# A change to a kernel

A Trainium2 kernel in Tile. Each change is traced through the code before it is run; then its result is given, and at the end why.

## The reference

~~~python
import numpy as np
def setup_inputs():
    m, k, n = 4096, 4096, 4096
    return {
        "a": np.random.randn(m, k).astype(np.float32),
        "b": np.random.randn(k, n).astype(np.float32),
        "bias": np.random.randn(n).astype(np.float32),
    }
def reference(a: np.ndarray, b: np.ndarray, bias: np.ndarray) -> np.ndarray:
    return np.tanh(np.matmul(a, b) + bias)
import numpy as _np_drawn
_drawn = setup_inputs
def setup_inputs():
    _np_drawn.random.seed(43460892)
    return _drawn()
~~~

## The kernel

This version passes the check below. Parts that the changes do not touch are left out, as marked.

~~~python
import heapq
from bisect import bisect_left, insort
from contextlib import ExitStack
import concourse.bass as bass
import concourse.tile as tile
from concourse import mybir
from concourse._compat import with_exitstack
from concourse.bass import ds
P = 128
QP = 32
NB = 512
NH = NB // 2
NCW = 2 * NB
T = 16
TB = 4
TP = T // 2
G = 2
WARM = 11
fp32 = mybir.dt.float32
fp16 = mybir.dt.float16
# ... lines 21 to 27 stand in the diff
ORDER = ((2, 3, 4, 5, 6, 7), (7, 6, 0, 5, 1, 4, 3, 2), (2, 0, 1, 3, 4, 5, 6, 7), (7, 6, 5, 4, 3, 2, 1, 0))
# ... lines 29 to 38 stand in the diff
    (0, 3, 3, 3, 3, 3, 3, 3),
)
BASIS = ("a11", "a12", "a22", "s2")
STORED = BASIS + ("s1", "s3", "s4")
Q_ORDER = (0, 2, 1, 3)
class Buf:
    def __init__(self, name, shape, dtype=fp16, cls="big", atoms=1):
        self.name, self.shape, self.dtype, self.cls = name, shape, dtype, cls
        self.atoms = range(atoms)
        self.writer, self.readers = {}, {}
        self.users = 0
        self.place = self.tile = None
# ... lines 51 to 56 stand in the diff
        self.atoms = range(2)
        self.writer, self.readers = {}, {}
        self.pe, self.rest = None, set()
        self.make = self.tile = None
    def __getitem__(self, key):
        if self.tile is None:
            self.tile = self.make(self.index)
        return self.tile[key]
class Op:
    __slots__ = (
        "n", "eng", "dur", "lag", "emit", "preds", "succs", "bufs", "nbytes", "hw", "soft", "early", "lead", "reach",
        "due", "left", "start", "done", "ready",
    )
class Plan:
    LATE = 0.1
    FAR = 50.0
    def __init__(self):
        self.ops = []
        self.bufs = []
        self.last_pe = None
    def buf(self, *args, **kw):
        buf = Buf(*args, **kw)
        self.bufs.append(buf)
        return buf
    def add(self, eng, dur, emit, reads=(), writes=(), nbytes=0, hw=True, soft=None, early=0.0, lead=0.0, reach=1e9, after=None, rate=None):
        op = Op()
        op.n, op.eng, op.dur, op.emit = len(self.ops), eng, dur, emit
        op.nbytes, op.hw, op.soft, op.early, op.lead = nbytes, hw, soft, early, lead
        op.reach = reach
        op.lag = 2.0 + nbytes / (rate or (375e3 if hw else 325e3)) if nbytes else self.LATE
        preds, seen = set(), {}
        for group, writing in ((reads, False), (writes, True)):
            for access in group:
                buf, atoms = access if isinstance(access, tuple) else (access, access.atoms)
                if isinstance(buf, Bank):
                    if eng == "PE":
                        preds |= buf.rest
                        buf.rest = set()
                        buf.pe = op
                        buf.writer, buf.readers = {}, {}
                        continue
                    if buf.pe:
                        preds.add(buf.pe)
                    buf.rest.add(op)
                else:
                    seen[buf] = True
                for i in atoms:
                    if i in buf.writer:
                        preds.add(buf.writer[i])
                    if writing:
                        preds.update(buf.readers.get(i, ()))
                        buf.writer[i], buf.readers[i] = op, []
                    else:
                        buf.readers.setdefault(i, []).append(op)
        if after:
            preds.add(after)
        preds.discard(op)
        op.bufs = [b for b in seen if b.cls]
        for b in op.bufs:
            b.users += 1
        if eng == "PE":
            if self.last_pe:
                preds.add(self.last_pe)
            self.last_pe = op
        op.preds = preds
        op.succs = []
        for p in sorted(preds, key=lambda p: p.n):
            p.succs.append(op)
        self.ops.append(op)
        return op
    def lag_between(self, p, s):
        return 0.0 if p.eng == s.eng and not p.nbytes else p.lag
    def rank(self):
        for op in reversed(self.ops):
            op.due = min(
                (s.due - self.lag_between(op, s) for s in op.succs), default=0.0
            ) - op.dur - (4.0 if op.nbytes else 0.0) - op.lead
        for op in self.ops:
            if op.soft is not None:
                after = max((p.due + p.dur + self.lag_between(p, op) for p in op.preds), default=op.due)
                op.due = min(op.due, after + op.soft)
        for op in self.ops:
            for b in op.bufs:
# ... lines 140 to 147 stand in the diff
                insort(queue[b.cls], b.order)
        ready = {e: [] for e in ("PE", "DVE", "ACT", "POOL", "SP")}
        busy = dict.fromkeys(ready, 0.0)
        pipes = ([], [])
        clock = [0.0, 0]
        events = [(0.0, -1, 0)]
        for op in self.ops:
            op.left = len(op.preds)
            op.ready = 0.0
            if not op.left:
                insort(ready[op.eng], (op.due, op.n))
# ... lines 159 to 172 stand in the diff
            live = [p for p in pipes if p]
            for p in live:
                p[0][0] -= (now - clock[0]) / len(live)
            clock[0] = now
            ended = False
            for p in live:
                while p and p[0][0] < 1e-6:
                    op = p.pop(0)[1]
                    op.done = now + 2.0
                    heapq.heappush(events, (op.done, op.n, 1))
# ... lines 183 to 190 left out
        while events:
            now = events[0][0]
            while events and events[0][0] <= now + 1e-9:
# ... lines 194 to 196 left out
                    next_flow(now)
                elif kind == 4:
                    op = self.ops[n]
                    flow(now)
                    pipes[op.hw].append([op.lag - 2.0, op])
                    next_flow(now)
                elif kind == 1:
                    op = self.ops[n]
                    done += 1
# ... lines 206 to 212 stand in the diff
                            if not s.left:
                                heapq.heappush(events, (now, s.n, 2))
                elif kind == 2:
                    op = self.ops[n]
                    insort(ready[op.eng], (op.due, op.n))
            for eng, waiting in ready.items():
                if busy[eng] > now + 1e-9:
                    continue
                for i, (_, n) in enumerate(waiting):
                    op = self.ops[n]
                    if not fits(op):
                        continue
# ... lines 225 to 231 stand in the diff
                        at_pe[0] = op.due
                    end = now + op.dur
                    busy[eng] = end
                    heapq.heappush(events, (end, -1, 0))
                    if op.nbytes:
                        heapq.heappush(events, (end, n, 4))
                        break
                    op.done = end + op.lag
                    heapq.heappush(events, (op.done, n, 1))
                    for s in op.succs:
                        s.ready = max(s.ready, end if s.eng == eng else op.done)
                        s.left -= 1
                        if not s.left:
                            heapq.heappush(events, (s.ready, s.n, 2))
                    break
        assert done == len(self.ops), (done, len(self.ops))
# ... lines 248 to 256 left out
):
    nc = tc.nc
    M, K = a.shape
    K2, N = b.shape
    assert (M, K, K2, N) == (4096, 4096, 4096, 4096)
    NC = N // NCW
    NP = M // (2 * P)
    KQ = K // 4
    singles = ctx.enter_context(tc.tile_pool(name="singles", bufs=1))
    places = ctx.enter_context(tc.tile_pool(name="places", bufs=1))
    psum = ctx.enter_context(tc.tile_pool(name="psum", bufs=1, space=bass.MemoryType.PSUM))
    dram = ctx.enter_context(tc.tile_pool(name="dram", bufs=1, space=bass.MemoryType.DRAM))
    ctx.enter_context(tc.manual_schedule())
    plan = Plan()
    add, new = plan.add, plan.buf
    def fixed(name, shape, dtype):
        buf = Buf(name, shape, dtype, cls=None)
        buf.tile = singles.tile(shape, dtype, name=name)
# ... lines 275 to 277 left out
    banks = [Bank(i) for i in range(8)]
    for bank in banks:
        bank.make = bank_tile
    scratch = []
    for i in range(NP):
        buf = Buf(f"scratch_{i}", None, cls=None, atoms=len(STORED))
        buf.tile = dram.tile([P, len(STORED), T, P], fp16, name=f"scratch_{i}")
        scratch.append(buf)
    states = []
    for i in range(NP // 2):
        buf = Buf(f"state_{i}", None, cls=None)
        buf.tile = dram.tile([P, 2, NB], fp32, name=f"state_{i}")
        states.append(buf)
    zeros = fixed("zeros", [P, NB], fp16)
    ident = fixed("ident", [P, P], fp16)
    LO, HI = ds(0, NH), ds(NH, NH)
    HALF = (LO, HI)
    def dve(n, emit, reads, writes, wide=False, **kw):
        add("DVE", 0.15 + n / (960 if wide else 1900), emit, reads, writes, **kw)
    def act(n, emit, reads, writes, **kw):
        add("ACT", 0.17 + n / 1200, emit, reads, writes, **kw)
    def tt(o, x, y, op, n, reads, writes, wide=True, **kw):
        dve(n, lambda: nc.vector.tensor_tensor(out=o(), in0=x(), in1=y(), op=op), reads, writes, wide, **kw)
    def copy(o, x, n, reads, writes, **kw):
        act(n, lambda: nc.scalar.copy(o(), x()), reads, writes, **kw)
    def at(buf, *key):
        key = key if len(key) > 1 else key[0] if key else slice(None)
        return lambda: buf[key]
    ALL = slice(None)
    def store(o, row, col, n):
        add(
            "SP", 0.34,
            lambda: nc.sync.dma_start(out=out[ds(row * P, P), ds(col, n)], in_=o[ALL]),
            (o,), (), nbytes=P * n * 4, soft=1.0,
        )
    def finish(src, row, col):
        o = new("o", [P, NB], fp32, "out")
        act(NB, lambda: nc.scalar.activation(o[ALL], src[ALL], TANH), (src,), (o,), soft=2.0)
        store(o, row, col, NB)
    stored, whole = set(), set()
    def transpose(dst, src, h=1, t0=0):
# ... lines 319 to 322 left out
        for t, n, order in split:
# ... lines 324 to 329 left out
    def load_rows(tl, srcs, nbytes, rate=325e3):
        def emit():
            for q in Q_ORDER:
                src, key = srcs(q)
                nc.gpsimd.dma_start(out=tl[(ds(q * QP, QP), *key)], in_=src)
        add("POOL", 4 * 0.55, emit, (), (tl,), nbytes=nbytes, hw=False, rate=rate)
    def natural(pair, kept):
        s = {}
        for name in ("a11", "a22", "a21", "a12"):
            r, h = int(name[1]) - 1, int(name[2]) - 1
            tl = new("nat", [P, 4, T * QP])
            s[name] = new(name, [P, T, P], atoms=2)
            def srcs(q, r=r, h=h):
                src = a[ds((2 * pair + r) * P, P), ds(q * KQ + h * T * QP, T * QP)]
# ... lines 344 to 376 left out
    def asum(s, name, x, y, op, over=None):
# ... lines 378 to 398 left out
    def b_atoms(t0, nt, half=None):
        return [2 * t + j for t in range(t0, t0 + nt) for j in ((0, 1) if half is None else (half,))]
    def load_b(dst, c, blk, h, j, t0=0, nt=TB, early=0.0):
        dx, dt = (1, QP) if h or blk else (TB, 1)
        off = b.offset + (h * T * QP + blk * TB * QP + t0 * dt) * N + c * NCW + j * NB
        def emit():
            if nt == 1:
                src = bass.AP(tensor=b.tensor, offset=off, ap=[[KQ * N, 4], [dx * N, QP], [1, NB]])
                nc.gpsimd.dma_start(out=dst[ALL, t0, ALL], in_=src)
                return
            for q in Q_ORDER:
                src = bass.AP(
# ... lines 411 to 413 left out
        add(
            "POOL", 0.55 * (1 if nt == 1 else 4), emit, (), ((dst, b_atoms(t0, nt)),),
            nbytes=nt * P * NB * 4, hw=False, early=early,
        )
    def raw_b(bop, c, name, blk, early=0.0):
        bop[name, blk] = new(name, [P, TB, NB], atoms=BATOMS)
        load_b(bop[name, blk], c, blk, int(name[1]) - 1, int(name[2]) - 1, early=early)
    def bsum(bop, name, blk, early=0.0):
        x, y = {"t1": ("b12", "b11"), "t2": ("b22", "t1"), "t3": ("b22", "b12"), "t4": ("b21", "t2")}[name]
        x, y = bop[x, blk], bop[y, blk]
        bop[name, blk] = bop["b12", blk] if name == "t3" else new(name, [P, TB, NB], atoms=BATOMS)
        tt(at(bop[name, blk]), at(x), at(y), SUB, TB * NB, (x, y), (bop[name, blk],), wide=False, early=early)
    def bsums(bop, blk, early=0.0):
        for name in ("t1", "t2", "t3", "t4"):
            bsum(bop, name, blk, early)
    def fine_right(bop, name, keep_raw=False, early=0.0):
        fine = {}
        tiles = [new(f"{k}{name}", [P, TP, NH], atoms=2) for k in ("f1", "f2", "f4", "f3")[:3 + keep_raw]]
        for i in range(2):
            top, low = bop[name, i], bop[name, 2 + i]
            t1, t2, t4 = tiles[:3]
            part = ds(i * TB, TB)
            ha, hb = b_atoms(0, TB, 0), b_atoms(0, TB, 1)
            def sub(o, x, y):
                (ob, ok, oa), (xb, xk, xa), (yb, yk, ya) = o, x, y
                tt(
                    at(ob, *ok), at(xb, *xk), at(yb, *yk), SUB, TB * NH,
                    ((xb, xa), (yb, ya)), ((ob, oa),), wide=False, early=early,
                )
            q11, q12 = (top, (ALL, ALL, LO), ha), (top, (ALL, ALL, HI), hb)
            q21, q22 = (low, (ALL, ALL, LO), ha), (low, (ALL, ALL, HI), hb)
            f1, f2, f4 = ((tl, (ALL, part, ALL), (i,)) for tl in (t1, t2, t4))
            f3 = (tiles[3], (ALL, part, ALL), (i,)) if keep_raw else q12
            sub(f1, q12, q11)
            sub(f2, q22, f1)
            sub(f3, q22, q12)
            sub(f4, q21, f2)
            for p, (tl, key, atoms) in {
                "p1": q11, "p2": q21, "p3": q22, "p7": f3, "p5": f1, "p6": f2, "p4": f4,
            }.items():
                fine[p, i] = (tl, i * TB if tl in tiles else 0, key[2], atoms)
        return fine
    def product(bank, left, right, t0, nt, start=False):
        for k in range(t0, t0 + nt, TB):
            rb = right[k // TB]
            def emit(k=k, rb=rb):
                for t in range(TB):
                    nc.tensor.matmul(
                        bank[ALL], left[ALL, k + t, ALL], rb[ALL, t, ALL],
                        start=start and k == t0 and t == 0, stop=k + t == t0 + nt - 1,
                        skip_group_check=True,
                    )
            add("PE", TB * 0.2158, emit, ((left, left.atoms), rb), (bank,))
    def fine_product(bank, half, left, right, p):
        buf, at_ = left[p]
# ... lines 469 to 477 left out
    D, Z, I, C = ([banks[i] for i in two] for two in ((2, 3), (0, 1), (6, 7), (4, 5)))
    def fine(pq, bop, right, name, left, const, filler):
        left = fine_left(pq, left)
        al, be = I
# ... lines 482 to 500 left out
        def place(w):
# ... lines 502 to 504 left out
        o, w, buf, atom = place("d")
# ... lines 506 to 528 left out
    def load_bias(c):
        k = {}
        k["b1"] = new("bias", [P, 2, NB], fp32, atoms=2)
        src = bias[ds(c * NCW, NCW)]
# ... lines 533 to 552 left out
    def work(duo, name, s, part=None, last=True):
        d, c, k, bop, pair = duo, duo.c, duo.k, duo.bop, duo.pairs[s]
        left, right, bank = {
# ... lines 556 to 558 left out
        bank = bank[s]
# ... lines 560 to 567 left out
        product(bank, a_[left], [bop.get((right, i)) for i in range(4)], t0, nt, start)
# ... lines 569 to 591 left out
        elif name == "P4":
            if part == 0:
                box, low = d.box[s], d.low
# ... lines 595 to 598 left out
    def after_p1(d, s, part):
        if d.x == 0:
            src, atom = (d.k["b1"], 0) if part != 1 else (d.box[s], 0)
            tt(at(D[s]), at(D[s]), at(src, ALL, atom), ADD, NB, (D[s], (src, (atom,))), (D[s],))
        copy(at(Z[s]), at(D[s]), NB, (D[s],), (Z[s],))
    def after_p6(d, s, part):
# ... lines 605 to 607 left out
        else:
            src, atom = (d.k["b1"], 1) if part != 1 else (d.box[s], 1)
# ... lines 610 to 635 left out
    def both(d, *names, part=None):
        for name in names:
            for s in range(2):
                work(d, name, s, part)
    def run_duo(d, before):
        d.p7, d.p5, d.u, d.wait = [None] * 2, [None] * 2, [None] * 2, [False] * 2
        d.as11, d.aside = {}, {}
        def fill():
            if before:
                before()
        def tail(*names):
            if d.last:
                for name, s in names:
                    work(d, name, s)
                for name, s in (("P3", 0), ("P4", 0), ("P3", 1), ("P4", 1)):
                    work(d, name, s)
                return None
            for name, s in (*names, ("P3", 0), ("P4", 0), ("P4", 1)):
                work(d, name, s)
            return lambda: work(d, "P3", 1)
        if d.parts:
            d.x = 0
            fill()
            d.box = [new("box", [P, 2, NB], fp32, atoms=2) for _ in range(2)]
            d.low = new("low", [P, 2, NB], fp32, atoms=2)
            both(d, "P1", "P7", "P6", "P2", "P5", "P4", part=0)
            d.u = [None] * 2
            both(d, "P1", "P7", "P6", "P2", "P5", part=1)
            work(d, "P3", 0, 1)
            work(d, "P4", 0, 1)
            work(d, "P4", 1, 1)
            return lambda: work(d, "P3", 1, 1)
        if d.x == 0:
            both(d, "P1")
            fill()
            both(d, "P7", "P6", "P5")
            return tail(("P2", 0), ("P2", 1))
        fine(d.a, d.bop, d.right["P1"], "P1", "a11", edge(d.k, 0), fill)
        for s in range(2):
            after_p1(d, s, None)
        if d.x == 1:
            both(d, "P7", "P6", "P5")
            return tail(("P2", 0), ("P2", 1))
        if d.x == 2:
            d.p7 = fine(d.a, d.bop, d.right["P7"], "P7", "s3", None, lambda: work(d, "P6", 0))
            lift(d, 0, None)
            work(d, "P6", 1)
            both(d, "P5")
            return tail(("P2", 0), ("P2", 1))
        d.p5 = [None] * 2
        d.p5 = fine(d.a, d.bop, d.right["P5"], "P5", "s1", edge(d.k, 1), lambda: p6_early(d, 0))
        finish_p6(d, 0)
        work(d, "P2", 0)
        d.p7 = fine(d.a, d.bop, d.right["P7"], "P7", "s3", None, lambda: work(d, "P6", 1))
        for s in range(2):
            lift(d, s, None)
        return tail(("P2", 1))
    def p6_early(d, s):
        product(Z[s], d.a[s]["s2"], [d.bop["t2", i] for i in range(4)], 0, T)
    def finish_p6(d, s):
        after_p6(d, s, None)
    class Fine:
        def __init__(self, pq, name, right, const=None):
            self.left, self.right = fine_left(pq, name), right
            self.al, self.be = self.here = next_banks()
            self.const = const or (at(zeros, ALL, LO), at(zeros), (zeros,))
        def run(self, bank, half, p):
            fine_product(bank, half, self.left, self.right, p)
        def head(self):
            al, be = self.al, self.be
            pre_al, pre_be, deps = self.const
            copy(at(al, ALL, HI), pre_al, NH, deps, ((al, (1,)),))
            copy(at(be), pre_be, NB, deps, (be,))
            u = new("u", [P, NH], fp32, "half")
            s = new("s", [P, NH], fp32, "half")
            self.run(al, 1, "p1")
            copy(at(al, ALL, LO), at(al, ALL, HI), NH, ((al, (1,)),), ((al, (0,)),))
            self.run(be, 0, "p5")
            self.run(be, 1, "p7")
            copy(at(s), at(be, ALL, HI), NH, ((be, (1,)),), (s,))
            self.run(al, 1, "p6")
            self.run(al, 0, "p2")
            copy(at(u), at(al, ALL, HI), NH, ((al, (1,)),), (u,))
            tt(at(al, ALL, HI), at(be, ALL, LO), at(u), ADD, NH, ((be, (0,)), u), ((al, (1,)),))
            tt(at(be, ALL, LO), at(u), at(s), ADD, NH, (u, s), ((be, (0,)),))
            tt(at(be, ALL, HI), at(al, ALL, HI), at(s), ADD, NH, ((al, (1,)), s), ((be, (1,)),))
        def tail(self):
# ... lines 723 to 737 stand in the diff
            self.run(1)
    ring = [0]
# ... lines 740 to 750 stand in the diff
            i = STORED.index(name)
            s[name] = new(name, [P, T, P], atoms=2)
            add(
                "SP", 0.34,
                lambda i=i, dst=s[name]: nc.sync.dma_start(out=dst[ALL], in_=scratch[pair][ALL, i, ALL, ALL]),
                ((scratch[pair], (i,)),), (s[name],), nbytes=P * T * P * 2, reach=REACH,
            )
        return s
    def natural_rows(pair, r, s):
        pq = [s.setdefault(f"a{r + 1}{h + 1}", new(f"a{r + 1}{h + 1}", [P, T, P], atoms=2)) for h in range(2)]
        for u in range(2):
            tl = new("nat", [P, 2, 2 * T * QP])
            def srcs(q, u=u):
                src = a[ds((2 * pair + r) * P + u * 2 * QP, 2 * QP), ds(q * KQ, KQ)]
                return src.rearrange("(mb p) k -> p mb k", p=QP), ()
            load_rows(tl, srcs, P * T * P * 4, 362e3)
            for h, dst in enumerate(pq):
                def emit(dst=dst, tl=tl, u=u, h=h):
                    transpose(dst[ALL, ALL, ds(u * 2 * QP, 2 * QP)], tl[ALL, ALL, ds(h * T * QP, T * QP)], h)
                add("DVE", turn_time(1024, h), emit, (tl,), ((dst, (u,)),), soft=SOFT)
    def upper(pair):
        if pair in stored:
            return fetch(("a11", "a12"), pair)
        s = {}
        natural_rows(pair, 0, s)
        keep(pair, s, ("a11", "a12"))
        return s
    def others(c, pair):
        if pair in whole:
            return fetch(("s3", "s2", "s1", "a22", "s4"), pair)
        if pair in stored:
            s = fetch(("a22", "s2", "a11", "a12"), pair)
            asum(s, "s3", "a22", "s2", SUB)
            asum(s, "s1", "s2", "a11", ADD, over="a11")
        else:
            s = fetch(("a11", "a12"), pair)
            natural_rows(pair, 1, s)
            asum(s, "s1", "a21", "a22", ADD)
            asum(s, "s3", "a11", "a21", SUB, over="a21")
            asum(s, "s2", "s1", "a11", SUB, over="a11")
            keep(pair, s, ("a22", "s2"))
            stored.add(pair)
        asum(s, "s4", "a12", "s2", SUB, over="a12")
        if c < NC - 1 and (pair in SUMS or c > 1):
# ... lines 795 to 852 stand in the diff
                st = new("st", [P, 2, NB], fp32, atoms=2)
                add(
                    "SP", 0.34,
                    lambda st=st, duo=duo: nc.sync.dma_start(out=st[ALL], in_=states[duo][ALL]),
                    (states[duo],), (st,), nbytes=P * NCW * 4, reach=REACH,
# ... lines 858 to 894 stand in the diff
    swapped = [(m, j) for m in (1, 0, 3, 2) for j in range(2)]
    H1 = (2, 0, 1, 3)
    g0, g1 = range(4), range(4, 8)
    def mb(m, j):
        return banks[2 * (m % 4) + j]
    for m in range(8):
        for h in range(2):
            aq[m, h] = new(f"o{m}{h}", [P, T, P], atoms=4)
    dve(NB, lambda: nc.vector.memset(zeros[ALL], 0.0), (), (zeros,))
# ... lines 904 to 908 left out
    add("PE", WARM * 0.2158, warm, (zeros,), (banks[0],))
    first = new("first", [P, 4, 4, TB * QP], atoms=4)
    for m in g0:
        src = a[ds(m * P, P), :].rearrange("p (q k) -> p q k", q=4)[:, :, ds(0, TB * QP)]
        add(
            "POOL", 0.55, lambda m=m, src=src: nc.gpsimd.dma_start(out=first[ALL, m], in_=src),
            (), ((first, (m,)),), nbytes=P * 4 * TB * QP * 4, hw=False,
        )
    add(
        "POOL", 0.5,
        lambda: nc.gpsimd.affine_select(
            out=ident[ALL], in_=ident[ALL], compare_op=mybir.AluOpType.is_equal, fill=0.0,
# ... lines 921 to 924 left out
    def raw(name, blk, split=False):
        bop[name, blk] = new(name, [P, TB, NB], atoms=BATOMS)
# ... lines 927 to 929 left out
    for t in range(TB):
        for name in ("b11", "b12"):
            if t == 0:
                bop[name, 0] = new(name, [P, TB, NB], atoms=BATOMS)
# ... lines 934 to 937 left out
    for blk in H1:
        raw("b21", blk)
        raw("b22", blk)
    def land(m, k0, nk, nrow):
        h, t0 = divmod(k0, T)
        tl = new("land", [P, 4 * nrow, nk * QP])
        def srcs(q):
            src = a[ds(m * P, nrow * P), ds(q * KQ + h * T * QP + t0 * QP, nk * QP)]
            return src.rearrange("(mb p) k -> p mb k", p=QP), ()
        load_rows(tl, srcs, nrow * P * nk * P * 4)
        for r in range(nrow):
            def emit(r=r):
                transpose(aq[m + r, h][ALL, ds(t0, nk), ALL], tl[ALL, ds(4 * r, 4), ALL], h, t0)
            add(
                "DVE", turn_time(P * nk, h, t0), emit, (tl,),
# ... lines 953 to 961 left out
    for m in (5, 4, 7, 6, 1, 0, 3, 2):
        land(m, T, T, 1)
    def right(kt, j):
        h, t = divmod(kt, T)
        return bop[f"b{h + 1}{j + 1}", t // TB], t % TB
    def mms(todo):
        reads, writes, steps = {}, [], []
        for m, j, kt, start, stop in todo:
            h, t = divmod(kt, T)
            reads.setdefault(aq[m, h], set()).add(t // TB)
            rb, tb = right(kt, j)
            steps.append((mb(m, j), aq[m, h], t, rb, tb, start, stop))
            reads.setdefault(rb, set()).update(b_atoms(tb, 1))
            if mb(m, j) not in writes:
                writes.append(mb(m, j))
# ... lines 977 to 983 left out
    def across(ms, k0, k1, fresh=False):
        for kt in range(k0, k1):
            mms([(m, j, kt, fresh and kt == k0, False) for m in ms for j in range(2)])
    def down(m, j, k0, k1, fresh=False, stop=False):
        for k in range(k0, k1, TB):
            end = min(k + TB, k1)
# ... lines 990 to 992 left out
    def put_aside(m, j):
        copy(at(spill[m], ALL, j), at(mb(m, j)), NB, (mb(m, j),), ((spill[m], (j,)),), soft=1.0)
    def take_up(m, j, k=None):
        bank, src = mb(m, j), spill[m]
        if k is None:
            dve(NB, lambda: nc.vector.tensor_copy(bank[ALL], src[ALL, j]), ((src, (j,)),), (bank,), True)
            return
        tt(
            at(bank), at(src, ALL, j), at(k["b1"], ALL, j), ADD, NB,
            ((src, (j,)), (k["b1"], (j,))), (bank,),
        )
    def turn_first(m):
        box = {}
        def emit():
            box["tp"] = tp = psum.tile([P, TB, P], fp16, name="tp", tag=f"ps_{4 + m}")
            for t in range(TB):
                nc.tensor.transpose(tp[:, t, :], first[ALL, m].rearrange("P q (x t) -> P t (q x)", t=TB)[:, t], ident[ALL])
        add("PE", TB * 0.1, emit, ((first, (m,)), ident), (banks[4 + m],))
        for t in range(0, TB, 2):
            eng, fn = (("ACT", nc.scalar.copy), ("DVE", nc.vector.tensor_copy))[m % 2 == 0]
            add(
                eng, 0.35, lambda t=t, fn=fn: fn(aq[m, 0][ALL, ds(t, 2), ALL], box["tp"][:, ds(t, 2), :]),
                (banks[4 + m],), ((aq[m, 0], (0,)),),
            )
    def row(m):
# ... lines 1018 to 1020 left out
    row(0)
    turn_first(2)
    row(1)
    turn_first(3)
    row(2)
    row(3)
# ... lines 1027 to 1044 left out
    across(g0, TP, T - 2)
    for m, j in rows4:
        down(m, j, T - 2, T, stop=True)
# ... lines 1048 to 1051 left out
    for m, j in rows4:
        down(4 + m, j, TP, T)
    for blk in H1[:3]:
        across(g1, T + blk * TB, T + blk * TB + TB)
    for m, j in swapped:
        down(4 + m, j, 2 * T - TB, 2 * T, stop=True)
        finish(mb(m, j), 4 + m, j * NB)
        take_up(m, j, k0)
    for m, j in swapped:
        down(m, j, T, 2 * T, stop=True)
        finish(mb(m, j), m, j * NB)
# ... lines 1063 to 1065 left out
    early = {*range(2 * G + 1, NP - 2, 2), NP - 2, NP - 1}
    stored |= early if TWO == 1 else set(range(NP))
    k, before, held = k0, None, None
    for c in range(NC):
        duos = [[2 * i, 2 * i + 1] for i in ORDER[c]]
        if c >= TWO:
            k = load_bias(c)
            finish_bias(k)
            bop, rights = {}, {}
            for name in ("b11", "b21"):
# ... lines 1076 to 1090 stand in the diff
            finish_bias(k)
            bop = {}
            for part in range(2):
                for blk in (2 * part, 2 * part + 1):
                    for name in ("b11", "b12", "b22", "b21"):
                        raw_b(bop, c, name, blk)
                    bsums(bop, blk)
        fines = {}
        for i, pairs in enumerate(duos):
            d = Duo()
            d.c, d.k, d.bop, d.pairs = c, k, bop, sorted(pairs)
            d.parts = c > 0 and i == 0
            d.last = d.stays = i == len(duos) - 1 and c < TWO - 1
            d.x = STEEP[c][i]
            if d.parts:
                d.a = held
            elif c == 0 or (c == 1 and not set(pairs) <= early):
                d.a = [
                    natural(p, c == 1 or p in early) if c == 0 or p not in early else fetched(p)
                    for p in d.pairs
                ]
            else:
                d.a = [fetched(p) for p in d.pairs]
            if c == TWO - 1 and not d.parts:
                for p, s in zip(d.pairs, d.a):
                    if p in SUMS:
                        keep(p, s, ("s1", "s3"))
            if d.x and not d.parts:
                for name, r in (("P1", "b11"), ("P7", "t3"), ("P5", "t1"))[:d.x]:
                    if name not in fines:
                        fines[name] = fine_right(bop, r)
# ... lines 1122 to 1137 stand in the diff
def kernel(**inputs):
    import numpy as _np
    import concourse.bacc as _bacc
    import concourse.tile as _tile
    from concourse import mybir as _mybir
    from concourse.bass_utils import run_bass_kernel_spmd as _run
    nc = _bacc.Bacc("TRN2", target_bir_lowering=False, num_devices=1)
    arrays, args = {}, []
    for name in _INS:
        a = _np.ascontiguousarray(inputs[name])
        if a.dtype.kind in "iu":
            a = a.astype(_np.int64)
        arrays[f"in_{name}_dram"] = a
        args.append(nc.dram_tensor(f"in_{name}_dram", a.shape, _mybir.dt.from_np(a.dtype), kind="ExternalInput").ap())
    for i, (shape, dtype) in enumerate(_OUTS):
        dt = _mybir.dt.from_np(_np.dtype(dtype))
        args.append(nc.dram_tensor(f"out_{i}_dram", shape, dt, kind="ExternalOutput").ap())
# ... lines 1155 to 1159 left out
~~~

## The check

Each version is built for the chip and then run in the instruction-level simulator with its race detector on. The run must end, and the outputs must be finite and agree with the reference within bounds. A version can fail by a data race, a semaphore race, a deadlock, NaN or inf, wrong values, a read of memory that it has not written, or a refusal by the build. The simulator fills memory that was never written with NaN and refuses most reads of bytes that still belong to an earlier tile. Tile gives a tile its slot at its first write; tiles of one tag take their slots in the order in which the code first writes them, while other ready work may be reordered; a deadlock over slots is found when the kernel is built.

## Change 1, to the kernel above

~~~diff
--- before.py
+++ after.py
@@ -21,7 +21,8 @@
 ADD = mybir.AluOpType.add
 SUB = mybir.AluOpType.subtract
 TANH = mybir.ActivationFunctionType.Tanh
-PLACES = {"big": 48, "out": 5, "half": 3}
+PLACES = 51
+UNITS = {"big": 4, "out": 2, "half": 1}
 TWO = 2
 NEAR = 8.0
 REACH = 20.0
@@ -29,10 +30,8 @@
 SUMS = tuple(range(14))
 SOFT = 1.5
 BEHIND = 2
-FINE = (
-    (), ("P1", "P7", "P5"),
-    ("P1", "P7", "P5", "P4", "P3"), ("P1", "P7", "P5", "P4", "P3"),
-)
+RISE = (4, 4, 4, 4, 4, 4, 4, 4)
+SECONDS = 4
 STEEP = (
     (0, 1, 1, 1, 1, 1),
     (0, 1, 2, 2, 2, 2, 2, 2),
@@ -51,6 +50,31 @@
         self.due = None
     def __getitem__(self, key):
         return self.tile[key]
+class Place:
+    def __init__(self, whole, at, units, over=None):
+        self.whole, self.at, self.units, self.over = whole, at, units, over
+        self.parts = []
+class Places:
+    def __init__(self, n):
+        self.free = {4: [Place(i, 0, 4) for i in range(n)][::-1], 2: [], 1: []}
+    def room(self):
+        return len(self.free[4]), len(self.free[2]), len(self.free[1])
+    def take(self, units):
+        if not self.free[units]:
+            over = self.take(2 * units)
+            over.tile = None if units == 2 else over
+            half = [Place(over.whole, over.at + i * units, units, over) for i in range(2)]
+            self.free[units].append(half[1])
+            return half[0]
+        return self.free[units].pop()
+    def give(self, place):
+        line = self.free[place.units]
+        mate = next((p for p in line if place.over and p.over is place.over), None)
+        if not mate:
+            line.append(place)
+            return
+        line.remove(mate)
+        self.give(place.over)
 class Bank:
     def __init__(self, index):
         self.index = index
@@ -140,8 +164,8 @@
                 b.due = op.due if b.due is None else min(b.due, op.due)
     def schedule(self):
         self.rank()
-        free = {cls: list(range(n))[::-1] for cls, n in PLACES.items()}
-        queue = {cls: [] for cls in PLACES}
+        places = Places(PLACES)
+        queue = {cls: [] for cls in UNITS}
         for i, b in enumerate(self.bufs):
             if b.users:
                 b.order = (b.due, i)
@@ -159,14 +183,21 @@
         done = 0
         at_pe = [min(op.due for op in self.ops if op.eng == "PE")]
         def fits(op):
-            want = {}
-            for b in op.bufs:
-                if b.place is None:
-                    want.setdefault(b.cls, []).append(b)
-            for cls, bs in want.items():
-                room, line = len(free[cls]), queue[cls]
-                near = (at_pe[0] + (op.early or 1e9), 0)
-                if room < len(bs) or room <= max(bisect_left(line, min(b.order, near)) for b in bs):
+            want = [b for b in op.bufs if b.place is None]
+            near = (at_pe[0] + (op.early or 1e9), 0)
+            for b in want:
+                until = min(b.order, near)
+                e4, e2, e1 = (bisect_left(queue[cls], until) for cls in UNITS)
+                w, h, q = places.room()
+                same = sum(x.cls == b.cls for x in want) - 1
+                q2 = max(0, (e1 - q + 1) // 2)
+                if b.cls == "big":
+                    ok = w > max(same, e4 + max(0, (e2 + q2 - h + 1) // 2))
+                elif b.cls == "out":
+                    ok = h + 2 * max(0, w - e4) > max(same, e2 + q2)
+                else:
+                    ok = q + 2 * max(0, h + 2 * max(0, w - e4) - e2) > max(same, e1)
+                if not ok:
                     return False
             return not want or op.due <= at_pe[0] + min(op.reach, self.FAR if op.early else 1e9)
         def flow(now):
@@ -206,7 +237,7 @@
                     for b in op.bufs:
                         b.users -= 1
                         if not b.users:
-                            free[b.cls].append(b.place)
+                            places.give(b.place)
                     if op.nbytes:
                         for s in op.succs:
                             s.left -= 1
@@ -225,7 +256,7 @@
                     waiting.pop(i)
                     for b in op.bufs:
                         if b.place is None:
-                            b.place = free[b.cls].pop()
+                            b.place = places.take(UNITS[b.cls])
                             queue[b.cls].remove(b.order)
                     op.start = now
                     if eng == "PE":
@@ -723,15 +754,16 @@
             self.run(self.be, 0, "p4")
             self.run(self.al, 1, "p3")
     class Plain:
-        def __init__(self, pq, name, right, pre=None):
+        def __init__(self, pq, name, right, pre=None, here=None):
             self.left, self.right, self.pre = [s[name] for s in pq], right, pre
-            self.here = next_banks()
+            self.fresh = not pre and not here
+            self.here = here or next_banks()
         def run(self, s):
             bank = self.here[s]
             if self.pre:
                 src, dep = self.pre(s)
                 copy(at(bank), src, NB, dep, (bank,))
-            product(bank, self.left[s], self.right, 0, T, not self.pre)
+            product(bank, self.left[s], self.right, 0, T, self.fresh)
         def head(self):
             self.run(0)
         def tail(self):
@@ -740,11 +772,16 @@
     def next_banks():
         ring[0] += 1
         return banks[2 * (ring[0] % 4)], banks[2 * (ring[0] % 4) + 1]
+    def finish_in(tl, s, row, col):
+        act(NB, lambda: nc.scalar.activation(tl[ALL, s], tl[ALL, s], TANH), ((tl, (s,)),), ((tl, (s,)),), soft=2.0)
+        add(
+            "SP", 0.34,
+            lambda: nc.sync.dma_start(out=out[ds(row * P, P), ds(col, NB)], in_=tl[ALL, s]),
+            ((tl, (s,)),), (), nbytes=P * NB * 4, soft=1.0,
+        )
     def finish_sum(bank, part, s, row, col):
-        o = new("o", [P, NB], fp32, "out")
-        tt(at(o), at(bank), at(part, ALL, s), ADD, NB, (bank, (part, (s,))), (o,), soft=3.0)
-        act(NB, lambda: nc.scalar.activation(o[ALL], o[ALL], TANH), (o,), (o,), soft=2.0)
-        store(o, row, col, NB)
+        tt(at(part, ALL, s), at(bank), at(part, ALL, s), ADD, NB, (bank, (part, (s,))), ((part, (s,)),), soft=3.0)
+        finish_in(part, s, row, col)
     def fetch(names, pair):
         s = {}
         for name in names:
@@ -795,58 +832,54 @@
             keep(pair, s, ("s1", "s3", "s4"))
             whole.add(pair)
         return s
-    def pass_one(c, k, bop, rights, duos, held, before):
-        b21 = [bop["b21", i] for i in range(4)]
+    waiting = []
+    def step(one, after):
+        one.head()
+        if waiting:
+            waiting.pop()()
+        def end():
+            one.tail()
+            for s, bank in enumerate(one.here):
+                after(s, bank)
+        waiting.append(end)
+    def pass_one(c, k, bop, rights, duos, held):
         later = []
+        def finish_two(bank, st, s, row, col):
+            o = new("o", [P, NB], fp32, "out")
+            tt(at(o), at(bank), at(st, ALL, s), ADD, NB, (bank, (st, (s,))), (o,), soft=3.0)
+            act(NB, lambda: nc.scalar.activation(o[ALL], o[ALL], TANH), (o,), (o,), soft=2.0)
+            store(o, row, col, NB)
+        def two(i, pq, st, pairs, here):
+            if i < SECONDS:
+                step(
+                    Fine(pq, "a12", rights["P2"]),
+                    lambda s, bank: finish_two(bank, st, s, 2 * pairs[s], c * NCW),
+                )
+                return
+            one = Plain(pq, "a12", [bop["b21", i] for i in range(4)], here=here)
+            step(one, lambda s, bank: finish(bank, 2 * pairs[s], c * NCW))
         for i, pairs in enumerate(duos):
             pq = held if i == 0 and held else [upper(p) for p in pairs]
             one = Fine(pq, "a11", rights["P1"], edge(k, 0))
             st = new("st", [P, 2, NB], fp32, atoms=2)
-            if i < BEHIND:
-                fill = [before] if i == 0 else [later[0].pop(0)]
-            else:
-                fill = later.pop(0)
-            one.head()
-            for f in fill[:1]:
-                f()
-            one.tail()
-            for s, bank in enumerate(one.here):
+            duo = min(pairs) // 2
+            def after_one(s, bank, st=st, duo=duo, i=i):
                 copy(at(st, ALL, s), at(bank), NB, (bank,), ((st, (s,)),))
-            for f in fill[1:]:
-                f()
-            duo = min(pairs) // 2
-            if i < len(duos) - 1:
-                add(
-                    "SP", 0.34,
-                    lambda st=st, duo=duo: nc.sync.dma_start(out=states[duo][ALL], in_=st[ALL]),
-                    (st,), (states[duo],), nbytes=P * NCW * 4, soft=3.0,
-                )
-            def rest(s, pq=pq, here=one.here, pairs=pairs):
-                product(here[s], pq[s]["a12"], b21, 0, T)
-                finish(here[s], 2 * pairs[s], c * NCW)
-            later.append([lambda s=s, rest=rest: rest(s) for s in range(2)])
-        for fill in later:
-            for f in fill:
-                f()
+                if s and i < len(duos) - 1:
+                    add(
+                        "SP", 0.34, lambda: nc.sync.dma_start(out=states[duo][ALL], in_=st[ALL]),
+                        (st,), (states[duo],), nbytes=P * NCW * 4, soft=3.0,
+                    )
+            step(one, after_one)
+            later.append((i, pq, st, pairs, one.here))
+            if len(later) > BEHIND:
+                two(*later.pop(0))
+        for x in later:
+            two(*x)
         return st
     def pass_two(c, k, bop, rights, duos, st):
         def pre(tl):
             return lambda s: (at(tl, ALL, s), ((tl, (s,)),))
-        def make(name, pq, src, right, const=None, start=None):
-            if name in FINE[c]:
-                return Fine(pq, src, rights[name], const)
-            return Plain(pq, src, [bop[right, i] for i in range(4)], start)
-        last = None
-        def step(one, after):
-            nonlocal last
-            one.head()
-            if last:
-                last()
-            def end():
-                one.tail()
-                for s, bank in enumerate(one.here):
-                    after(s, bank)
-            last = end
         for i, pairs in enumerate(duos):
             duo = min(pairs) // 2
             if i:
@@ -858,37 +891,40 @@
                 )
             p7 = new("p7", [P, 2, NB], fp32, atoms=2)
             cs = new("cs", [P, 2, NB], fp32, atoms=2)
+            fine = ("P7", "P5", "P4", "P3")[:RISE[i]]
             pq = [others(c, p) for p in pairs]
+            def make(name, pq, src, right, const=None, start=None, fine=fine):
+                if name in fine:
+                    return Fine(pq, src, rights[name], const)
+                return Plain(pq, src, [bop[right, i] for i in range(4)], start)
             def after_seven(s, bank, p7=p7):
                 copy(at(p7, ALL, s), at(bank), NB, (bank,), ((p7, (s,)),))
             def after_six(s, bank, st=st):
-                if "P6" in FINE[c]:
-                    tt(at(st, ALL, s), at(bank), at(st, ALL, s), ADD, NB, (bank, (st, (s,))), ((st, (s,)),))
-                else:
-                    copy(at(st, ALL, s), at(bank), NB, (bank,), ((st, (s,)),))
+                copy(at(st, ALL, s), at(bank), NB, (bank,), ((st, (s,)),))
             def after_five(s, bank, st=st, cs=cs, p7=p7, pairs=pairs):
                 tt(at(cs, ALL, s), at(bank), at(st, ALL, s), ADD, NB, (bank, (st, (s,))), ((cs, (s,)),), soft=3.0)
-                o = new("o", [P, NB], fp32, "out")
-                tt(at(o), at(cs, ALL, s), at(p7, ALL, s), ADD, NB, ((cs, (s,)), (p7, (s,))), (o,), soft=6.0)
-                act(NB, lambda o=o: nc.scalar.activation(o[ALL], o[ALL], TANH), (o,), (o,), soft=2.0)
-                store(o, 2 * pairs[s] + 1, c * NCW + NB, NB)
                 tt(at(st, ALL, s), at(st, ALL, s), at(p7, ALL, s), ADD, NB, ((st, (s,)), (p7, (s,))), ((st, (s,)),), soft=8.0)
-            def after_four(s, bank, st=st, pairs=pairs):
-                if "P4" in FINE[c]:
+                tt(at(p7, ALL, s), at(cs, ALL, s), at(p7, ALL, s), ADD, NB, ((cs, (s,)), (p7, (s,))), ((p7, (s,)),), soft=6.0)
+                finish_in(p7, s, 2 * pairs[s] + 1, c * NCW + NB)
+            def after_four(s, bank, st=st, pairs=pairs, fine=fine):
+                if "P4" in fine:
                     finish_sum(bank, st, s, 2 * pairs[s] + 1, c * NCW)
                 else:
                     finish(bank, 2 * pairs[s] + 1, c * NCW)
-            def after_three(s, bank, cs=cs, pairs=pairs):
-                if "P3" in FINE[c]:
+            def after_three(s, bank, cs=cs, pairs=pairs, fine=fine):
+                if "P3" in fine:
                     finish_sum(bank, cs, s, 2 * pairs[s], c * NCW + NB)
                 else:
                     finish(bank, 2 * pairs[s], c * NCW + NB)
+            for p in fine:
+                if p not in rights:
+                    name = {"P7": "t3", "P5": "t1", "P4": "t4", "P3": "b22"}[p]
+                    rights[p] = fine_right(bop, name, early=NEAR)
             step(make("P7", pq, "s3", "t3"), after_seven)
             step(make("P6", pq, "s2", "t2", start=pre(st)), after_six)
             step(make("P5", pq, "s1", "t1", edge(k, 1), lambda s: (at(k["b1"], ALL, s), ((k["b1"], (s,)),))), after_five)
             step(make("P4", pq, "a22", "t4", start=pre(st)), after_four)
             step(make("P3", pq, "s4", "b22", start=pre(cs)), after_three)
-        return last
     bop, aq, spill = {}, {}, {}
     nobank = {}
     rows4 = [(m, j) for m in range(4) for j in range(2)]
@@ -1076,15 +1112,17 @@
                 for blk in range(4):
                     raw_b(bop, c, name, blk, NEAR)
             rights["P1"] = fine_right(bop, "b11", True, NEAR)
-            st = pass_one(c, k, bop, rights, duos, held, before)
+            if SECONDS:
+                rights["P2"] = fine_right(bop, "b21", True, NEAR)
+            if before:
+                waiting.append(before)
+            st = pass_one(c, k, bop, rights, duos, held)
             for blk in range(4):
                 for name in ("b12", "b22"):
                     raw_b(bop, c, name, blk, NEAR)
                 bsums(bop, blk, NEAR)
-            for name, p in (("t3", "P7"), ("t2", "P6"), ("t1", "P5"), ("t4", "P4"), ("b22", "P3")):
-                if p in FINE[c]:
-                    rights[p] = fine_right(bop, name, early=NEAR)
-            before, held = pass_two(c, k, bop, rights, duos[::-1], st), None
+            pass_two(c, k, bop, rights, duos[::-1], st)
+            before = held = None
             continue
         if c:
             k = load_bias(c)
@@ -1122,16 +1160,19 @@
             d.right = fines
             before = run_duo(d, before)
             held = d.a
-    before()
-    pools = {
-        "big": lambda i, buf: places.tile(buf.shape, buf.dtype, name=buf.name, tag=f"big{i}"),
-        "out": lambda i, buf: places.tile(buf.shape, buf.dtype, name=buf.name, tag=f"out{i}"),
-        "half": lambda i, buf: places.tile(buf.shape, buf.dtype, name=buf.name, tag=f"half{i}"),
-    }
+    waiting.pop()()
+    def place_tile(buf):
+        place = buf.place
+        if place.units == 4:
+            return places.tile(buf.shape, buf.dtype, name=buf.name, tag=f"big{place.whole}")
+        over = place.over if place.over.units == 4 else place.over.over
+        if over.tile is None:
+            over.tile = places.tile([P, 2 * NB], fp32, name="parts", tag=f"big{place.whole}")
+        return over.tile[ALL, ds(place.at * NH, place.units * NH)]
     for op in plan.schedule():
         for buf in op.bufs:
             if buf.tile is None:
-                buf.tile = pools[buf.cls](buf.place, buf)
+                buf.tile = place_tile(buf)
         op.emit()
 _INS = ['a', 'b', 'bias']
 _OUTS = [((4096, 4096), 'float32')]
~~~

### Trace

1. The hunks, in order.
- `PLACES = 51` and `UNITS` replace three pools by one pool of 51 wholes. A "big" buffer takes a whole, an "out" half of one, a "half" a quarter.
- `FINE` gives way to `RISE` and `SECONDS = 4`.
- New classes `Place` and `Places`; `schedule`, `fits`, the freeing and the taking use them.
- `Plain` gains `here` and `fresh`. `finish_in` is new, and `finish_sum` writes back into its part.
- `step` moves out of `pass_two`, with `waiting` in place of `last`. `pass_one` is rewritten, with `two` and `finish_two`.
- `pass_two` makes `fine` per duo, writes one of its second-row outputs through `p7`, and builds `rights` on demand.
- The driver adds `rights["P2"]` and puts `before` into `waiting`. `place_tile` replaces the three pool lambdas.

2. Sizes of the views. A whole split by `place_tile` becomes `[P, 2 * NB]` fp32, 4096 bytes per partition. An "out" buffer is `[P, NB]` fp32, 2048 bytes: `ds(place.at * NH, place.units * NH)` gives columns 0 to 511 or 512 to 1023. A quarter is 256 columns, the shape of `u` and `s`. Big buffers such as `[P, TB, NB]` fp16 or `[P, 2, NB]` fp32 also take 4096 bytes. The tag `big{whole}` therefore does not grow. The old total was 48·4 + 5·2 + 3·1 = 205 KiB, the new one 51·4 = 204 KiB, which is 208,896 bytes and smaller. Space holds.

3. `take` by hand. The first "out" calls `take(2)` with an empty line, so `over = self.take(4)` pops the object W0. The line `over.tile = None if units == 2 else over` sets W0.tile to None. Two halves are made with `over` = W0; one is returned, the other kept. A first "half" calls `take(1)`, gets a two-unit place H, sets `H.tile = H`, and makes two quarters. `place_tile` skips to `place.over.over` for quarters, so `H.tile` is never read. Offsets and parents are right.

4. `give` by hand. When both halves of W0 come back, the second finds its mate by `p.over is place.over`, and `self.give(place.over)` appends W0. The object returned to `free[4]` is the same W0, not a copy. A later big takes it by `free[units].pop()`; a later "out" may split it again.

5. Does a second split of W0 obtain a new tile? The reset to None is in `take`, and `take` is called only inside `schedule`. The lines from `waiting.pop(i)` through `break` show no yield. The loop ends at `assert done == len(self.ops)`, and the emission `for op in plan.schedule()` sits outside. The return after the assert is left out, but no printed line hands an op out while events run. So all the resets happen before the first `place_tile` call, and nothing resets the attribute between emissions.

6. Following that through emission. First split of W0: `over.tile is None`, so `over.tile = places.tile(... tag=f"big{place.whole}")` makes tile X on tag big0. W0 is merged, a big buffer takes it, and `place.units == 4` makes tile Y on the same tag, in a pool with `bufs=1`. W0 is freed and split again: `over.tile` is still X, so the new "out" or "half" buffer is a view of X. X is now accessed after Y.

7. Is the sequence split, big, split on one object reached? The free line is a stack, so a merged whole is the next one popped. The program makes hundreds of big buffers through 51 wholes, and splits recur all along: each `finish` takes an "out" briefly, each `Fine.head` takes two quarters. To avoid the sequence, every split would have to use wholes never given to a big in between. With the stack order and waiting bigs in `queue["big"]`, that is not credible.

8. What Tile does with X, Y, X. A tile's release depends on all its accessors, and Y's first write needs the one slot of big0, hence X's release. X's release waits for the later access through X, which is emitted after Y on the fixed schedule. Those later ops depend on earlier work, Y's users included, and sit behind Y's writer in engine order. The wait closes on itself. A deadlock over slots is found when the kernel is built.

9. `fits` in passing. It counts wholes, halves and quarters with the queue ahead. For `want` empty it skips the loop and returns `not want`, true. A wrong count here would trip in `take` or at the assert; none is seen in a hand case with one "out" and one big.

10. `pass_one` banks at c = 2. `ring` advances only through `next_banks`, used by `Fine.__init__` and by `Plain` without `here`. Of the printed lines, none before c = 2 calls it, so the start is 0. The eight duos of `ORDER[2]` with `BEHIND = 2` give: one0 ring 1, one1 2, one2 3, two(0) 4, one3 5, two(1) 6, one4 7, two(2) 8, one5 9, two(3) 10, one6 11, then two(4). Since 4 < `SECONDS` is false, two(4) is `Plain(..., here=one4.here)`.

11. Do one4's banks survive until two(4)? Ring 7 mod 4 is 3, banks 6 and 7. Ring 11 mod 4 is also 3, banks 6 and 7. `one6.head()` runs first, and its `copy(at(be), pre_be, ...)` and products overwrite one4's sum. Then two(4) calls `product(..., self.fresh)` with `fresh` False and adds a12·b21 onto one6's content. The rows of duo 4 would receive another duo's a11 product. The accesses are ordered by `Bank` tracking, so this is finite but wrong: a second fault, met only at run time.

12. two(5) by the same count: one5 is ring 9, mod 4 is 1; later steps are two(3) 10, one6 11, one7 12. No reuse, so that case is clean.

13. Remaining places. `finish_in` applies TANH in place in SBUF on ScalarE; its DMA reads the same atom, and the `add` tracking orders them. In `after_five` the `st` update reads `p7` before the new `p7` write, as needed. `finish_sum` overwrites `part` only after its last reader for that column. `waiting` starts with `before` and is popped once by the first `step`; the last closure is popped by `waiting.pop()()`. `rights` names P7, P5, P4, P3 are built before `make`, from `bop` entries that `bsums` and `raw_b` fill. These places hold.

14. Weighing. Two faults stand. The stale `over.tile` makes an earlier tile be used again after its slot's next tile was emitted, and it is met while the kernel is built. The bank reuse in `two(4)` would give wrong values only if the build succeeded. The forecast is a build-time deadlock over the `big` slots, with wrong values as the next candidate.

Verdict before the run: it deadlocks (chance of passing: 4 in 100).

### Result

The version deadlocked.

~~~text
DeadlockException: Deadlock detected!
Tile t1_915 (needed by I-916, InstTensorTensor from kernel.py::331) is waiting for a slot of tag 'big0' of pool 'places' (bufs=1); all of that tag's slots are held by parts_859.
Tile nat_938 (needed by I-939, InstDMACopy from kernel.py::365) is waiting for a slot of tag 'big13' of pool 'places' (bufs=1); all of that tag's slots are held by land_640.
If the tiles on a line above must be live at the same time, raise bufs= for their tag or give some of them another tag.
  line 1196, in kernel: with _tile.TileContext(nc) as tc:
~~~

## Trying a fix

Steps 5 to 8 found this: `t1_915` waits for `big0`, held by `parts_859`, a split's tile kept for later views; `nat_938` behind `land_640` on `big13` is likely downstream. Each split needs a fresh parent. Step 11's bank overwrite is mended too, by `BEHIND = 1`.

~~~diff
--- before.py
+++ after.py
@@ -30,5 +30,5 @@
 SUMS = tuple(range(14))
 SOFT = 1.5
-BEHIND = 2
+BEHIND = 1
 RISE = (4, 4, 4, 4, 4, 4, 4, 4)
 SECONDS = 4
@@ -63,5 +63,7 @@
         if not self.free[units]:
             over = self.take(2 * units)
-            over.tile = None if units == 2 else over
+            if units == 2:
+                over = Place(over.whole, over.at, over.units)
+            over.tile = None
             half = [Place(over.whole, over.at + i * units, units, over) for i in range(2)]
             self.free[units].append(half[1])
~~~

A fresh parent gives each split its own tile, so no view reaches past a later big tile; `give` merges that parent unchanged. With one4 on ring r, two(3) takes r+1, one5 r+2 and one6 r+3, and two(4) ends before one7 reaches r+4. The shorter delay changes the plan, though it holds fewer buffers. The numerics of fine P2 and left-out helpers remain the main risk; passing is more likely than not. Chance of passing: 75 in 100.

The patched version passed the check.

The run confirms that the two hunks together pass the check; the patched version was not run on a chip. Fresh parents cure the deadlock. No run tested either hunk alone, and the bank overwrite rests on the count. `BEHIND = 1` leaves one first product fewer between a duo's own first and second products, except for the last two duos. Starting the plain second from `pre(st)` on new banks would be another place to mend that; no run tried it, and `pre` is local to `pass_two`.

## Why change 1 failed

A tile's release waits for all its accessors, so on a tag with one slot no view of a tile may come after the next tile's first write where its use depends on that write or sits behind it in engine order. The code emits only after planning, so a tile cached on a reused `Place` needs an owner per split. The original kernel made a new tile for every buffer, with separate tags `out{i}` and `half{i}`, and kept no tile on a place.

On a chip. The build stops while the instructions are being ordered, so no program exists and nothing reaches a chip.

The trace in hindsight. The trace's forecast was right. Steps 5 and 6 decided it.

Step 7 overstates: "a merged whole is the next one popped" holds only if no other whole is given back in between, since `give` appends each one.

Step 8's claim that the later ops "sit behind Y's writer in engine order" was a guess. Step 5 rested partly on a left-out return. The result settles that the sequence is reached and the wait closes.

Steps 10 and 11 recount correctly. No run showed that second fault; by the count, the shorter delay in the patched version removes it.

To carry over. When a planner assigns storage in one pass and tiles are made in a later pass, check that a tile cached on a reusable place object belongs to one split, because a reset made during planning does nothing between emissions.
